# A change to a kernel

A Trainium2 kernel in raw Bass. Each change is traced through the code before it is run; then its result is given, and at the end why.

## The inputs

From the reference program:

~~~python
D_MODEL = 1024
BATCH = 1
SEQ = 256
DEPTH = 1
N_Q_HEADS = 16
N_KV_HEADS = 2
HEAD_DIM = 64
Q_PER_KV = N_Q_HEADS // N_KV_HEADS
WINDOW = 128
BLOCK = 128
ROPE_THETA = 500000.0
ROPE_DIM = HEAD_DIM // 4
ATTN_W = N_Q_HEADS * HEAD_DIM
KV_W = N_KV_HEADS * HEAD_DIM
CONV_CH = D_MODEL
CONV_WIDTH = 31
D_FF = 2816
PLE_DIM = 256
EPS = 1e-6
NEG_INF = -1e30
SPLIT_SIZES = (ATTN_W, KV_W, KV_W, 2 * CONV_CH, 2 * D_MODEL)
D_IN = sum(SPLIT_SIZES)
N_MOD = 9
GLA_HEADS = 4
GLA_DK = D_MODEL // 2
GLA_DV = D_MODEL
GLA_HK = GLA_DK // GLA_HEADS
GLA_HV = GLA_DV // GLA_HEADS
GLA_RANK = 16
GLA_TAU = 16.0
GLA_CHUNK = 64
FOX_HEADS = 16
FOX_HD = D_MODEL // FOX_HEADS
FOX_W = FOX_HEADS * FOX_HD
Q_BLOCK = 128
SPLITS = (GLA_DK, GLA_DK, GLA_DV, GLA_RANK, GLA_DV, FOX_W, FOX_W, FOX_W, FOX_HEADS, D_MODEL, D_MODEL)
IN_COLS = 2 * GLA_DK + 2 * GLA_DV + GLA_RANK + 3 * FOX_W + FOX_HEADS + 2 * D_MODEL
_drawn_inputs = setup_inputs
def setup_inputs(seed=0):
    out = dict(first_inputs(seed))
    for name, value in second_inputs(seed + 1).items():
        if name != "x":
            out[name + "_2"] = value
    return out
def setup_inputs(seed=0):
    import zlib
    import numpy as np
    out = dict(_drawn_inputs(seed))
    spreads = {}
    factors = {'mix_norm': 2.753,
     'q_norm': 8.0,
     'k_norm': 8.0,
     'sinks': 32.934,
     'dw_b': 4.133,
     'conv_ln_g': 3.019,
     'conv_ln_b': 8.0,
     'ffn2_norm': 3.12,
     'ple_gate_norm': 42.515,
     'g_post_2': 12.546,
     'b_a_2': 6.257,
     'b_f_2': 64.0,
     'g_gla_2': 29.6,
     'ple_norm': 6.191,
     'w_pb_2': 4.959}
    for name, (base, spread) in spreads.items():
        noise = np.random.default_rng([zlib.crc32(name.encode()), seed]).standard_normal(out[name].shape)
        drawn = base * np.exp(spread * noise) if base else spread * noise
        out[name] = __import__('jax').numpy.asarray(drawn.astype(out[name].dtype))
    for name, factor in factors.items():
        out[name] = (out[name] * factor).astype(out[name].dtype)
    return out
~~~

## The kernel

This version passes the check below. Parts that the changes do not touch are left out, as marked.

~~~python
from contextlib import ExitStack
import concourse.bass as bass
from concourse import mybir
F32 = mybir.dt.float32
F32R = mybir.dt.float32r
BF16 = mybir.dt.bfloat16
I32 = mybir.dt.int32
ALU = mybir.AluOpType
ACT = mybir.ActivationFunctionType
AX = mybir.AxisListType.X
P = 128
S = 256
T = S // P
D = 1024
KC = D // P
FF = 2816
FC = FF // P
HALF = 256
# ... lines 19 to 24 left out
TAPS = 31
NH = 16
HD = 64
GH = 4
GDK = 128
GDV = 256
LEVELS = [64, 32, 16, 8, 4, 2, 1]
AUG = HD + 2
# ... lines 33 to 38 left out
NROW = len(ROWS)
C_ID, C_ONES, C_TRI, C_D, C_W, C_COS, C_SIN, C_GLA = 0, 128, 256, 384, 512, 640, 656, 672
# ... lines 41 to 62 left out
def two_blocks(nc, A, consts, out):
    ctx = ExitStack()
    with ctx:
# ... lines 66 to 93 left out
        par = keep("par", [P, KC, NROW])
        csil = keep("csil", [P, KC])
# ... lines 96 to 108 left out
        rt = keep("rt", [P, 3, 36])
        rs36 = keep("rs36", [P, 36])
# ... lines 111 to 133 left out
        uT, _, e = place("uT", [P, KC, S + TAPS - 1], F32, e)
# ... lines 135 to 138 left out
        pown, _, e = place("pown", [P, 2, S], F32, e)
# ... lines 140 to 150 left out
        kTz, _, e = place("kTz", [P, 2, 2, S], F32, e)
# ... lines 152 to 156 left out
        grow, _, _ = place("grow", [P, D], F32, B0 + 4096)
        pin, _, _ = place("pin", [P, T, 256], F32, B0 + 12288)
# ... lines 159 to 172 left out
        zt, _, _ = place("zt", [P, T, 512], F32, B0)
# ... lines 174 to 183 left out
        smT, _, e = place("smT", [32, S], F32, e)
# ... lines 185 to 188 left out
        ps = ctx.enter_context(nc.psum_tensor("ps", [P, 8, 512], F32))
        def acc(t, s):
            return ps[:, 2 * t + s, :]
# ... lines 192 to 196 left out
        ident = const[:, C_ID:C_ID + P]
        ones = const[:, C_ONES:C_ONES + P]
        sems = {}
        def sem(name):
            if name not in sems:
                sems[name] = ctx.enter_context(nc.semaphore(name))
            return sems[name]
        units = []
        MIX = [("conv", 0), ("conv", 1), ("qkv", 0), ("qkv", 1), ("qkv", 2), ("conv", 2), ("conv", 3)]
        MIX += [("gate", i) for i in range(4)]
        MIX_AT = {b: p for p, b in enumerate(MIX)}
        NMIX = 4 * len(MIX)
        Q1 = 4 * MIX_AT[("qkv", 2)] + 4
# ... lines 210 to 241 left out
        u_wo = row_units(A["w_out"][0])
# ... lines 243 to 251 left out
        u_mix2 = [M2 + 4, cols_units(w_in2, c2[0], 512)]
# ... lines 253 to 267 left out
        hi_ready, lo_ready, used = sem("w_hi_ready"), sem("w_lo_ready"), sem("unit_used")
# ... lines 269 to 271 left out
            def to(self, n):
                while self.at < min(n + LEAD, NU):
                    self.part(self.at)
                    self.at += 1
# ... lines 276 to 281 left out
        def gain(key, c):
            if key == "f0":
                return gain0[:, c:c + 1]
            r = ROW[SCALE_ROW[key]]
# ... lines 286 to 292 stand in the diff
        POST = {"emb": 0, "f2": 1, "mix2": 2, "f3": 3}
        SKEW = 4
# ... lines 295 to 297 left out
        def turn_to(key, t, c, n=1):
            if group(key) == 4:
                return ps[:, 4 + 2 * t + c // 4, (c % 4) * P:(c % 4 + n) * P]
# ... lines 301 to 307 stand in the diff
        ADA_F = 24
        MOD_AT = {}
        for f in range(3):
            MOD_AT.update({(f"f{f}", 5): (3 * f,), (f"f{f}", 9): (3 * f + 1,), (f"f{f}", UPB + 1): (3 * f + 2,)})
        TURN_BANKS = [4, 6, 5, 7]
# ... lines 313 to 318 stand in the diff
            return OA_BANKS if key == "oa" else ATT_BANKS if key in ("att", "att2") else TURN_BANKS
        block = ctx.enter_context(nc.Block())
# ... lines 321 to 327 left out
        def _(sp):
            def load_unit(u):
                src, nk, n = units[u]
                if u >= RING:
                    sp.wait_ge(used, u - RING + 1)
# ... lines 333 to 352 left out
        def _(pool):
            w_ada = A["w_ada_2"][0].rearrange("(c p) n -> c p n", p=P)
            def load_ada(i0, i1):
                for i in range(i0, i1):
                    m, k = i // KC, i % KC
                    if i >= 3:
                        pool.wait_ge(sem("ada_used"), i - 2)
                    pool.dma_start(ada[:, i % 3, :], w_ada[k, :, m * D:(m + 1) * D]).then_inc(sem(f"ada_landed{i % 3}"), 16)
# ... lines 361 to 382 left out
            for g in range(3):
                pool.dma_start(GT[:, g, :], A["g_post_2"][0, g].partition_broadcast(P)).then_inc(sem("gpost_landed"), 16)
# ... lines 385 to 389 left out
            for g in range(2):
                c = POOL_CH[g]
                for k in range(TAPS):
                    if k == 0:
                        pool.wait_ge(sem("conv_first"), 2 * (g + 1))
                        continue
                    n = (TAPS - 1) * g + k - 1
                    if (g, k) in POOL_OWN:
# ... lines 398 to 407 stand in the diff
                        pool.wait_ge(sem("conv_product"), 2 * fed)
# ... lines 409 to 418 stand in the diff
            pool.wait_ge(sem("x_ready"), 20)
            pool.dma_start(glam[:, :, :], consts[:, C_GLA:NCONST].rearrange("p (m n) -> p m n", n=P)).then_inc(sem("glam_landed"), 16)
            pool.dma_start(ggla[:, :], A["g_gla_2"][0].partition_broadcast(P)).then_inc(sem("glam_landed"), 16)
        @block.scalar
        def _(act):
            def hi_part(u):
                _, nk, n = units[u]
                act.wait_ge(landed[u % RING], need[u])
                act.activation(w_hi[:, u % RING, 0:nk * n], raw[:, u % RING, 0:nk * n], ACT.Copy).then_inc(hi_ready, 1)
            w = Stream(hi_part)
            tables = [0]
            def load_table(f):
                if tables[0] >= 1:
                    act.wait_ge(sem("table_used"), tables[0])
                tables[0] += 1
                act.activation(epsb[:, 1:2], epsb[:, 0:1], f).then_inc(sem("table_used"), 1)
            def square_root(key, dst, src, scale):
                act.activation(dst, src, ACT.Sqrt, scale=scale, bias=epsb[:, 0:1]).then_inc(sem("sqrt_ready"), 1)
# ... lines 437 to 452 left out
            def tile_hi(key, t):
                n = group(key)
                for c in range(0, KC, n):
                    act.wait_ge(sem("turned"), 8 * TURN[key] + 4 * t + (c + n) // 2)
                    dst = a_hi[:, c:c + n, t * P:(t + 1) * P]
                    if key in MODS:
# ... lines 459 to 461 left out
                        for k in range(c, c + n):
                            act.activation(shift[:, k, :], turn_to(key, t, k), ACT.Identity, scale=modA[:, g, k:k + 1], bias=modB[:, g, k:k + 1])                               .then_inc(sem("shifted"), 1)
                        act.wait_ge(sem("shifted"), KC * (T * g + t) + c + n)
                        i = act.activation(dst, shift[:, c:c + n, :], ACT.Copy)
                    elif key in SCALE_ROW:
                        for k in range(c, c + n):
                            i = act.activation(dst[:, k - c, :], turn_to(key, t, k), ACT.Copy, scale=gain(key, k))
                    else:
                        i = act.activation(dst, turn_to(key, t, c, n).rearrange("p (c n) -> p c n", c=n), ACT.Copy)
                    i.then_inc(sem("act_hi"), n // 2)
# ... lines 472 to 479 stand in the diff
                    if key == "f0":
                        i = act.activation(hi[:, c, :], src, ACT.Copy, scale=gain(key, c))
                    else:
                        i = act.activation(hi[:, c, :], src, ACT.Copy)
# ... lines 484 to 490 left out
            def post_and_norm(prev, key, end):
# ... lines 492 to 495 left out
                act.wait_ge(used, end)
# ... lines 497 to 501 left out
            def ffn_part(f):
                up, dn = ffn[f]
                for j in range(UPB):
# ... lines 505 to 511 stand in the diff
                        hidden_hi(f, j - 1)
                    w.to(up + 4 * j + 8)
                    act.wait_ge(used, up + 4 * j + 4)
                    for t in range(T):
                        if j >= 2:
                            act.wait_ge(sem("hid_ready"), f * UPB + j - 1)
                        act.activation(sg[:, j % 2, t, :], acc(t, j % 2)[:, 0:HALF], ACT.Silu,
                                       scale=rstd[:, t:t + 1] if f < 2 else 1.0).then_inc(sem("silu_ready"), 1)
# ... lines 520 to 524 left out
                if f < 3:
                    act.wait_ge(sem("brow_used"), f + 1)
                    act.activation(m_hi[:, :], acc_m[:, (3 * f + 2) % 2, :], ACT.Copy).then_inc(sem("gate_hi"), 1)
# ... lines 528 to 552 left out
                act.wait_ge(sem("uT_ready"), 3 + 2 * g)
# ... lines 554 to 556 left out
            def products(n, g_last=1):
                for _ in range(n):
                    i = made[0]
                    if i == 2 * len(FED) or FED[i // 2][0] > g_last:
                        return
                    g, k = FED[i // 2]
                    if begun[0] == g:
                        first_tap(g)
                        begun[0] += 1
                    c, j = POOL_CH[g] + i % 2, i // 2
                    if i % 2 == 0 and j >= 2:
                        a, b = FED[j - 2]
                        act.wait_ge(sem("pool_step"), (TAPS - 1) * a + b)
                    act.activation(prod[:, j % 2, i % 2, :], uT[:, c, k:k + S], ACT.Copy, scale=par[:, c, k:k + 1]).then_inc(sem("conv_product"), 1)
                    made[0] += 1
            def weigh(i):
# ... lines 573 to 582 left out
                for q in range(nh):
                    act.activation(pr[:, i % 2, q * L:(q + 1) * L], ps[:, 4, q * L:(q + 1) * L], ACT.Exp, bias=s[:, 1, q:q + 1],
                                   scale=qs[:, n, h0 + q:h0 + q + 1], accum_out=s[:, 2, q:q + 1]).then_inc(sem("a1_exp"), 1)
                act.wait_ge(sem("a1_sink"), i + 1)
                act.activation(s[:, 3, 0:nh], s[:, 4, 0:nh], ACT.Exp).then_inc(sem("a1_exp"), 1)
            def take_turned(i):
# ... lines 589 to 591 left out
                act.activation(pt[:, i % 2, :], ps[:, 5, :], ACT.Copy).then_inc(sem("a1_pt"), 1)
            act.dma_start(ident, consts[:, C_ID:C_ID + P]).then_inc(sem("ident_landed"), 16)
# ... lines 594 to 600 stand in the diff
            first_norm()
# ... lines 602 to 635 stand in the diff
                act.wait_ge(used, M1 + slot + 1)
                if p == 0:
                    act.wait_ge(sem("rstd_ready"), NORM["mix"] + 1)
                for t in range(T):
                    r = rstd[:, t:t + 1]
                    if kind == "conv":
                        if j >= 2:
                            act.wait_ge(sem("cub_ready"), j - 1)
                        act.activation(csg[:, j % 2, t, :], acc(t, p % 2)[:, HALF:], ACT.Sigmoid, scale=r).then_inc(sem("csg_ready"), 1)
                        if j == 3 and t == T - 1:
                            load_table(ACT.Exp)
                    elif kind == "qkv":
                        n = 512 if j < 2 else 256
                        act.activation(qkv[:, t, 512 * j:512 * j + n], acc(t, p % 2)[:, 0:n], ACT.Copy, scale=r)
                        n = 512 if j < 2 else 2 * HD
                        act.activation(qsq[:, t, 8 * j:8 * j + n // HD, :].rearrange("p h d -> p (h d)"), acc(t, p % 2)[:, 0:n],
                                       ACT.Square, scale=r).then_inc(sem("mix_evac"), 1)
                    else:
                        act.activation(gates[:, t, 512 * j:512 * j + 512], acc(t, p % 2), ACT.Copy, scale=r).then_inc(sem("mix_evac"), 1)
            act.wait_ge(used, M1 + NMIX)
# ... lines 656 to 662 stand in the diff
                    act.activation(v, v, ACT.Sigmoid).then_inc(sem("gates_ready"), 1)
            load_table(ACT.Sqrt)
# ... lines 665 to 670 left out
            act.activation(lnt[:, 1, :], lnt[:, 0, :], ACT.Sqrt).then_inc(sem("sqrt_ready"), 1)
            load_table(ACT.Silu)
            for c in range(KC):
# ... lines 674 to 676 left out
                act.activation(cf[:, c, :], y[:, c, :], ACT.Silu, scale=par[:, c, g:g + 1], bias=par[:, c, b:b + 1]).then_inc(sem("cf_ready"), 1)
# ... lines 678 to 708 left out
            def between(b):
                if b in (2, 3):
                    act.wait_ge(sem("z_turned"), b - 1)
# ... lines 712 to 723 left out
                if 8 <= b <= 11:
                    act.wait_ge(sem("z_turned"), b - 5)
                    dst = qb if b < 10 else kb
                    for i in range(2):
                        h0 = 8 * (b % 2) + 2 * i
                        act.activation(dst[:, h0:h0 + 2, :].rearrange("p h n -> p (h n)"), ps[0:AUG, 4 + i, :], ACT.Copy)\
                           .then_inc(sem("qkb_act"), 1)
# ... lines 731 to 736 stand in the diff
                    act.activation(dd[:, :, :], dd[:, :, :], ACT.Exp, scale=1.0 / 16.0).then_inc(sem("decay_ready"), 1)
                w.to(u1 + 2)
# ... lines 739 to 753 stand in the diff
                        i = act.activation(ra[:, t, 512 * (b - 5):512 * (b - 4)], src, ACT.Silu)
                    elif b in (7, 8, 9, 10):
                        act.wait_ge(sem("z_turned"), b - 5)
                        i = act.activation(aug[:, t, :, 0:HD], src.rearrange("p (h d) -> p h d", d=HD), ACT.Copy,
                                           scale=HD ** -0.5 if b < 9 else 1.0)
                    else:
                        i = act.activation(vb[:, t, 512 * (b - 11):512 * (b - 10)], src, ACT.Copy)
# ... lines 761 to 766 stand in the diff
                                   ACT.Square, accum_out=ga_ss[:, 0, t * GH + q:t * GH + q + 1]).then_inc(sem("gla_squares"), 1)
            act.wait_ge(sem("gla_squares"), T * GH)
            square_root("gla", ga_ss[:, 3, :], ga_ss[:, 0, :], 1.0 / GDV)
            load_table(ACT.Exp)
            G = u_mix2[13]
            def evict_gates2(b):
                act.wait_ge(used, G + 4 * b + 4)
                for t in range(T):
                    act.activation(gates2[:, t, 512 * b:512 * b + 512], acc(t, b % 2), ACT.Copy).then_inc(sem("gates2_evac"), 1)
# ... lines 776 to 810 left out
        def _(dve):
# ... lines 812 to 822 left out
            def rsqrt(dst, src, scale, tmp, signal=None, count=0):
                v, a = tmp[0], tmp[1]
                then(dve.tensor_scalar(v, src, scale, EPS, ALU.mult, ALU.add))
                then(dve.tensor_scalar(dst.bitcast(I32), v.bitcast(I32), -0.5, 1597463007.0, ALU.mult, ALU.add))
                for n in range(3):
                    then(dve.tensor_tensor(a, dst, dst, ALU.mult))
                    then(dve.scalar_tensor_tensor(a, a, -0.5, v, ALU.mult, ALU.mult))
                    i = dve.scalar_tensor_tensor(dst, a, 1.5, dst, ALU.add, ALU.mult)
                    if n == 2 and signal is not None:
                        i.then_inc(signal, 1)
                        dve.wait_ge(signal, count)
                    else:
                        then(i)
            def inverse_root(key, dst, src, scale, tmp, signal=None, count=0):
                v, a = tmp[0], tmp[1]
                i = dve.tensor_scalar(v, src, scale, EPS, ALU.mult, ALU.add)
                if key == "ln":
                    i.then_inc(sem("var_ready"), 1)
                    dve.wait_ge(sem("var_ready"), 1)
                else:
                    then(i)
                dve.wait_ge(sem("sqrt_ready"), ROOTS.index(key) + 1)
                then(dve.reciprocal(dst, a))
                then(dve.tensor_tensor(a, dst, dst, ALU.mult))
                then(dve.scalar_tensor_tensor(a, a, -0.5, v, ALU.mult, ALU.mult))
                i = dve.scalar_tensor_tensor(dst, a, 1.5, dst, ALU.add, ALU.mult)
                if signal is not None:
                    i.then_inc(signal, 1)
                    dve.wait_ge(signal, count)
                else:
                    then(i)
            def small(r, n=2):
                return [rt[:, 0, 0:n], rt[:, 1, 0:n]]
# ... lines 856 to 915 left out
            def add_to_x(key, factor, t, end=None):
                if t == 0:
                    dve.wait_ge(sem("first_tile"), FIRST_TILE[key])
                else:
                    dve.wait_ge(used, end)
                for n in range(2):
                    c = slice(512 * n, 512 * (n + 1))
                    dve.scalar_tensor_tensor(x[:, t, c], acc(t, n), factor, x[:, t, c], ALU.mult, ALU.add).then_inc(sem("x_ready"), 1)
# ... lines 924 to 929 left out
                tile_lo(key, 1)
                row_scales(key)
# ... lines 932 to 939 stand in the diff
                    if key == "f0":
                        i = dve.scalar_tensor_tensor(lo[:, c, :], src, gain(key, c), hf, ALU.mult, ALU.subtract)
# ... lines 942 to 944 left out
            def ffn_part(f):
# ... lines 946 to 952 stand in the diff
                        hidden_lo(f, j - 1)
                    take_mods(FFN[f], j)
                    if f < 3 and j >= 1:
                        ada_products(ADA_F * f + 2 * (j - 1), 2)
# ... lines 957 to 984 left out
            def ada_products(i0, n):
                for i in range(i0, i0 + n):
                    m, k = i // KC, i % KC
                    dve.wait_ge(sem(f"ada_landed{i % 3}"), 16 * (i // 3 + 1))
                    if k == 0:
# ... lines 990 to 993 left out
                        ins = dve.tensor_scalar(acc_m[:, m % 2, :], ada[:, i % 3, :], csil[:, 0:1], None, ALU.mult)
                    else:
                        dve.wait_ge(sem("ada_used"), i)
                        ins = dve.scalar_tensor_tensor(acc_m[:, m % 2, :], ada[:, i % 3, :], csil[:, k:k + 1], acc_m[:, m % 2, :],
# ... lines 998 to 1064 left out
            def conv(n, limit=2 * TAP2):
                for i in range(tapped[0], min(tapped[0] + n, limit)):
# ... lines 1067 to 1069 left out
                    part = ps[:, 6 + g, (i % 2) * S:(i % 2 + 1) * S]
                    if i % TAP2 == 0:
                        dve.wait_ge(sem("uT_ready"), 2 + 2 * g)
                        if g == 1:
                            dve.wait_ge(sem("qT_ready"), 2)
                    if k == 0:
                        r = ROW[("dw_b", 0)]
                        ins = dve.tensor_scalar(part, src, par[:, c, 0:1], par[:, c, r:r + 1], ALU.mult, ALU.add)
                    else:
                        dve.wait_ge(sem("conv_step"), i - 1)
                        ins = dve.scalar_tensor_tensor(y[:, c, :] if k == TAPS - 1 else part, src, par[:, c, k:k + 1], part, ALU.mult, ALU.add)
# ... lines 1081 to 1113 left out
            dve.memset(uT[:, :, 0:TAPS - 1], 0.0).then_inc(sem("uT_ready"), 1)
            dve.wait_ge(sem("small_landed"), 128)
            for r in (0, HD):
                dve.memset(gqT[r:r + 16, :], 1.0).then_inc(sem("gqT_ready"), 1)
            dve.tensor_scalar(nsink[:, :], sinkb[:, :], -1.0, None, ALU.mult).then_inc(sem("nsink_ready"), 1)
            z = qkv[:, :, 0:18 * HD].rearrange("p t (h d) -> p t h d", d=HD)
            sums36 = rt[:, 2, :].rearrange("p (t h) -> p t h", t=T)
            rs = rs36[:, :].rearrange("p (t h) -> p t h", t=T)
            def sum_heads(j):
                dve.wait_ge(sem("mix_evac"), 2 * (j + 1))
                h = slice(8 * j, 8 * j + (8 if j < 2 else 2))
                dve.tensor_reduce(sums36[:, :, h], qsq[:, :, h, :], AX, ALU.add).then_inc(sem("heads_summed"), 1)
# ... lines 1126 to 1135 stand in the diff
                    dve.tensor_tensor(q[:, :, :, 0:16], q[:, :, :, 0:16],
                                      gq[:, 0:16].unsqueeze(1).unsqueeze(1).to_broadcast([P, T, NH, 16]), ALU.mult)
                    dve.wait_ge(sem("k_scaled"), 1)
                    then(dve.tensor_tensor(kn, kn, gk[:, :].unsqueeze(1).unsqueeze(1).to_broadcast([P, T, 2, HD]), ALU.mult))
                elif part == 3:
                    cos, sin = (const[:, c0:c0 + 8 * T].rearrange("p (t d) -> p t d", t=T).unsqueeze(2).to_broadcast([P, T, 18, 8])
                                for c0 in (C_COS, C_SIN))
                    for n, (half, of) in enumerate([(0, cos), (1, sin), (1, cos), (0, sin)]):
                        dve.tensor_tensor(rope[:, :, n, :, :], z[:, :, :, 8 * half:8 * half + 8], of, ALU.mult).then_inc(sem("rope_made"), 1)
                elif part == 4:
# ... lines 1146 to 1148 left out
                    for t in range(T):
                        dve.tensor_copy(kdup[:, t, :, :, :], z[:, t, NH:, :].unsqueeze(2).to_broadcast([P, 2, 2, HD])).then_inc(sem("qk_ready"), 1)
                elif part == 5:
                    dve.wait_ge(sem("rope_made"), 4)
                    dve.memset(kTz[:, :, :, :], 0.0).then_inc(sem("kTz_cleared"), 1)
            TAPS_IN = {slot: 0 if slot < 7 or 16 <= slot < 26 else 3 if slot < A0 else 4 for slot in range(NMIX)}
            TAPS_IN[13] = 2
            def gated_conv(p):
                j = MIX[p][1]
                for t in range(T):
                    dve.wait_ge(sem("csg_ready"), 2 * j + t + 1)
                    if j >= 2:
                        dve.wait_ge(sem("conv_turned"), j - 1)
                    ins = dve.scalar_tensor_tensor(cub[:, j % 2, t, :], acc(t, p % 2)[:, 0:HALF], rstd[:, t:t + 1],
                                                   csg[:, j % 2, t, :], ALU.mult, ALU.mult)
                ins.then_inc(sem("cub_ready"), 1)
            for slot in range(NMIX):
                p, i = slot // 4, slot % 4
# ... lines 1167 to 1172 stand in the diff
                if 1 <= a <= NG:
                    take_values(a - 1)
                if slot in (13, 17):
                    sum_heads(slot // 4 - 3)
                if Q1 <= slot < Q1 + 7:
# ... lines 1178 to 1190 stand in the diff
                w.to(u_ap + k + 4)
                conv(4)
            conv(2 * TAP2)
# ... lines 1194 to 1197 left out
            for c in range(0, KC, 2):
                v = y[:, c:c + 2, :]
                dve.tensor_tensor(v, v, lnb[:, 0, :].unsqueeze(1).to_broadcast([P, 2, S]), ALU.subtract).then_inc(sem("yc_ready"), 1)
# ... lines 1201 to 1203 left out
            def scaled(c):
                v = y[:, c:c + 2, :]
                dve.tensor_tensor(v, v, lnb[:, 1, :].unsqueeze(1).to_broadcast([P, 2, S]), ALU.mult).then_inc(sem("yn_ready"), 1)
# ... lines 1207 to 1229 left out
            dve.wait_ge(sem("grow_landed"), 16)
# ... lines 1231 to 1254 left out
            def masked(i):
# ... lines 1256 to 1261 left out
                for tile in range(T):
                    src = ps[:, 4 + tile, :].rearrange("p (h n) -> p h n", n=P)
                    if i == 0:
                        ins = dve.tensor_tensor(AT[:, tile, :, :], src, m, ALU.mult)
                    else:
                        then(dve.tensor_tensor(tmp, src, m, ALU.mult))
                        ins = dve.tensor_tensor(AT[:, tile, :, :], AT[:, tile, :, :], tmp, ALU.add)
# ... lines 1269 to 1290 left out
            for b in BLOCKS2:
                u1 = after2(b)
# ... lines 1293 to 1318 left out
                    dve.wait_ge(sem("z_turned"), 2)
# ... lines 1320 to 1323 left out
                if 8 <= b <= 11:
                    dve.wait_ge(sem("z_turned"), b - 5)
# ... lines 1326 to 1332 left out
                if 7 <= b <= 10:
                    dve.wait_ge(sem("z_turned"), b - 5)
                    if b == 7:
                        dve.wait_ge(sem("F_ready"), 1)
                    f = Fc[:, :, 8 * ((b - 7) % 2):8 * ((b - 7) % 2) + 8]
                    one, col, sign = (HD, HD + 1, 1.0) if b < 9 else (HD + 1, HD, -1.0)
# ... lines 1339 to 1344 stand in the diff
                for q in range(GH):
                    c = slice(q * GDV, (q + 1) * GDV)
                    i = dve.scalar_tensor_tensor(va[:, t, c], ps[:, 4 + 2 * t + q // 2, (q % 2) * GDV:(q % 2 + 1) * GDV],
# ... lines 1348 to 1362 stand in the diff
                if step in (OA_AT + 1, OA_AT + 2):
                    turned_lo("oa", b_hi, b_lo, cs=range(4 * (step - OA_AT - 1), 4 * (step - OA_AT)))
# ... lines 1365 to 1367 left out
            dve.wait_ge(used, u_pb)
# ... lines 1369 to 1383 left out
        def _(pe):
            def slot(u, buf, kk, n, c0=0, c1=None):
# ... lines 1386 to 1445 left out
            def first_cols(u0, dst, key, src, turn_at):
                for t in range(T):
                    for i in range(4):
# ... lines 1449 to 1451 left out
                        for kk in range(2):
# ... lines 1453 to 1457 left out
                            ins = pe.matmul(dst(t), a[1], slot(u0 + i, w_hi, kk, 512), start=False, stop=kc == KC - 1)
# ... lines 1459 to 1473 left out
            def busy(n, bank):
                for _ in range(n):
                    pe.matmul(ps[:, bank, :].rearrange("p (h k) -> p h k", k=P), identb[:, :], maskD[:, :].unsqueeze(1).to_broadcast([P, 4, P]),
                              start=True, stop=True, skip_group_check=True)
# ... lines 1478 to 1517 left out
                        pe.wait_ge(sem("pin_landed"), 16)
# ... lines 1519 to 1632 left out
            def k_turn():
                pe.wait_ge(sem("qk_ready"), T)
                for g in range(2):
                    for t in range(T):
# ... lines 1637 to 1649 stand in the diff
                        i_ = pe.transpose(ps[:, Q_BANKS[c], (k % 2) * S + t * P:(k % 2) * S + (t + 1) * P], qkv[:, t, k * P:(k + 1) * P], ident)
# ... lines 1651 to 1653 left out
            pe.transpose(ps[:, 1, 0:KC], grow8[:, :], ident[0:KC, 0:KC]).then_inc(sem("gain0_turned"), 1)
# ... lines 1655 to 1660 left out
            def evacuated(p):
                kind, j = MIX[p]
                if kind == "conv":
                    pe.wait_ge(sem("cub_ready"), j + 1)
                else:
                    pe.wait_ge(sem("mix_evac"), 2 * (j + 1) if kind == "qkv" else 6 + 2 * (j + 1))
            for step in range(NMIX):
# ... lines 1668 to 1675 left out
                if step == A0:
                    pe.wait_ge(sem("qT_ready"), 4)
                    pe.wait_ge(sem("kT_ready"), 4)
# ... lines 1679 to 1689 left out
                if step == 0:
                    first_cols(M1, lambda t: acc(t, 0), "mix", x, 2)
# ... lines 1692 to 1705 stand in the diff
            turn("att", qkv)
            pe.wait_ge(sem("mix_evac"), 14)
            for k in range(KC):
                act_ready("att", k)
                row_unit(u_ap + k, k, KC - 1, a_hi, a_lo)
                if k == KC - 2:
                    pe.wait_ge(sem("conv_step"), TAP2)
                    pe.wait_ge(sem("pool_step"), TAPS - 1)
# ... lines 1714 to 1718 left out
            pe.wait_ge(sem("pool_step"), 2 * (TAPS - 1))
# ... lines 1720 to 1742 left out
            for t in range(T):
                pe.wait_ge(sem("x_ready"), 4 * (NORM["gate"] - 1) + 2 * t + 2)
                for k in range(2):
                    pe.wait_ge(lo_ready, u_pp + k + 1)
                    i = row_half(u_pp + k, k, t, 1, b_hi, b_lo, 0)
                    if t == T - 1:
                        i.then_inc(used, 1)
                if t == 0:
                    turn_tile("gate", x, 1)
# ... lines 1752 to 1763 stand in the diff
                    pe.wait_ge(sem("decayed"), i)
                if i == NSTEP - 1:
                    for q in range(GH):
                        ins = pe.matmul(ps[:, 4, q * P:(q + 1) * P], kd[:, q * S:q * S + P], qd[:, q * S + P:(q + 1) * S], start=True, stop=True)
                else:
                    for tile in range(T):
                        for q in range(GH):
# ... lines 1771 to 1775 left out
                            ins = pe.matmul(ps[:, 4 + tile, q * P:(q + 1) * P], k_, q_, start=True, stop=True)
                ins.then_inc(sem("gla_scores"), 1)
            for b in BLOCKS2:
                u0 = u_mix2[b]
                if b >= 2:
                    pe.wait_ge(sem("mix2_evac"), 4 if b == 2 else 2 * (b - 1))
# ... lines 1782 to 1787 left out
                for i in range(4):
                    col_unit(u0 + i, 2 * i, lambda t: acc(t, b % 2))
                    if b == 2 and i == 0:
                        for t in range(T):
                            ins = pe.transpose(ps[:, 6, 32 * t:32 * t + 32], smT[:, t * P:(t + 1) * P], ident[0:32, 0:32])
# ... lines 1793 to 1795 left out
                    if b in (2, 3):
                        pe.wait_ge(sem("mix2_evac"), 2 * b)
                        if b == 3:
                            pe.wait_ge(sem("qka_ready"), 1)
                        for q in range(GH):
                            for t in range(T):
                                ins = pe.transpose(ps[:, 4 + q // 2, (q % 2) * S + t * P:(q % 2) * S + (t + 1) * P],
                                                   zt[:, t, q * P:(q + 1) * P], ident)
                        ins.then_inc(sem("z_turned"), 1)
                    if b == 2:
                        pe.wait_ge(sem("nf_ready"), 1)
                        for q in range(GH):
                            ins = pe.matmul(ps[:, 6 + q // 2, (q % 2) * S:(q % 2 + 1) * S], wa2[:, q * P:(q + 1) * P], smT[0:16, :],
# ... lines 1809 to 1817 left out
                    if 8 <= b <= 11:
                        pe.wait_ge(sem("mix2_evac"), 2 * b)
# ... lines 1820 to 1827 left out
                        for q in range(8):
                            for t in range(T):
                                ins = pe.transpose(ps[0:AUG, 4 + q // 2, (q % 2) * S + t * P:(q % 2) * S + (t + 1) * P],
                                                   aug[:, t, q, :], ident)
                        ins.then_inc(sem("z_turned"), 1)
# ... lines 1833 to 1842 left out
            for t in range(T):
                for q in range(GH):
                    dst = ps[:, 4 + 2 * t + q // 2, (q % 2) * GDV:(q % 2 + 1) * GDV]
                    v = [va[:, s, q * GDV:(q + 1) * GDV] for s in range(T)]
                    if t == 0:
                        ins = pe.matmul(dst, AT[:, 0, q, :], v[0], start=True, stop=True)
                    else:
                        pe.matmul(dst, AT[:, 2, q, :], v[0], start=True, stop=False)
                        ins = pe.matmul(dst, AT[:, 1, q, :], v[1], start=False, stop=True)
# ... lines 1852 to 1856 left out
                    pe.wait_ge(sem("mix2_evac"), 26)
# ... lines 1858 to 1881 left out
            last_rows(u_pb, KC, a_hi, a_lo, bank=4, late=lambda part: turn_tile("merge2", gates2, 0, 4 * part, 4 * part + 4))
            pe.wait_ge(sem("gated2_a"), 2)
# ... lines 1884 to 1890 stand in the diff
        "dw_w", "dw_b", "conv_ln_g", "conv_ln_b", "conv_proj", "w_out", "ffn2_norm", "ffn2_wgu", "ffn2_wdown",
        "ple_proj", "ple_norm", "ple_gate_norm", "ple_gate_w", "c_2", "w_ada_2", "b_ada_2", "g_pre_2", "g_post_2",
# ... lines 1893 to 1912 left out
~~~

## The check

Each version is built for the chip and then run in the instruction-level simulator with its race detector on. The run must end, and the outputs must be finite and agree with the reference within bounds. A version can fail by a data race, a semaphore race, a deadlock, NaN or inf, wrong values, a read of memory that it has not written, or a refusal by the build. The simulator fills memory that was never written with NaN and refuses most reads of bytes that still belong to an earlier tile. The race detector takes semaphore waits and drains, with what follows from them, as order. Queue order serves between TensorE's matmuls and transposes, except in the row-tile case below; on another engine it does not order a compute instruction's write after an earlier compute instruction's read, whatever the distance. It also counts as data races, when nothing orders them, two engines on one PSUM bank and 32-partition quadrant, reads included; two matmuls from different row tiles of one tiling mode into one bank and quadrant; and two Pool instructions in which different Q7 cores both read or both write the same 16 partitions, the cores being counted from each operand's start partition. A wait on an engine's compute instruction covers its earlier compute instructions. Most reads of SBUF or PSUM bytes last written under another tensor's name are refused, padding included.

## Change 1, to the kernel above

~~~diff
--- before.py
+++ after.py
@@ -286,7 +286,7 @@
             return par[:, c, r:r + 1]
         MODS = {"f2": 0, "mix2": 1, "f3": 2}
         FFN = ["f0", "f1", "f2", "f3"]
-        ROOTS = ["heads", "ln", "f2_1", "f2_post0", "mix2_0", "f2_post1", "mix2_1", "gla",
+        ROOTS = ["ln", "f2_1", "f2_post0", "mix2_0", "f2_post1", "mix2_1", "gla",
                  "mix2_post0", "f3_0", "mix2_post1", "f3_1", "f3_post0", "f3_post1"]
         XQ = 4
         XW = D // XQ
@@ -301,7 +301,8 @@
             return ps[:, 4 + c // 2, (2 * t + c % 2) * P:(2 * t + c % 2 + n) * P]
         POOL_CH = [2, 6]
         VECT_CH = [0, 4]
-        POOL_OWN = {(0, k) for k in range(5, 11)} | {(1, k) for k in range(TAPS) if k % 5 in (2, 4)}
+        LATER = [(0, k) for k in range(14, TAPS)] + [(1, k) for k in range(1, TAPS)]
+        POOL_OWN = {(0, 5), (0, 8), (0, 11)} | set(LATER[2:36:3])
         FED = [(g, k) for g in range(2) for k in range(TAPS) if k > 0 and (g, k) not in POOL_OWN]
         TAP2 = 2 * TAPS
         A0 = NMIX - 13
@@ -313,6 +314,7 @@
         ATT_BANKS = [4, 5, 4, 5]
         OA_BANKS = [6, 7, 6, 7]
         A2, OA_AT = 3, 4
+        UT_BANKS = [4, 5, 5, 5]
         K_BANK, Q_BANKS = 7, [4, 7, 4, 5]
         NSTEP = 2 + len(LEVELS)
         def banks(key):
@@ -398,10 +400,9 @@
                         own += 1
                         v = pown
                         pool.wait_ge(sem("pool_step"), n)
-                        for half in range(2):
-                            pool.tensor_scalar(pown[:, half, :], uT[:, c + half, k:k + S], par[:, c + half, k:k + 1], None, ALU.mult)\
-                                .then_inc(sem("pool_product"), 1)
-                        pool.wait_ge(sem("pool_product"), 2 * own)
+                        pool.tensor_tensor(pown[:, :, :], uT[:, c:c + 2, k:k + S], par[:, c:c + 2, k:k + 1].to_broadcast([P, 2, S]), ALU.mult)\
+                            .then_inc(sem("pool_product"), 1)
+                        pool.wait_ge(sem("pool_product"), own)
                     else:
                         v = prod[:, fed % 2, :, :]
                         fed += 1
@@ -409,10 +410,10 @@
                     if n >= 1 and (g, k) not in POOL_OWN:
                         pool.wait_ge(sem("pool_step"), n)
                     pool.tensor_tensor(y[:, c:c + 2, :], y[:, c:c + 2, :], v[:, :, :], ALU.add).then_inc(sem("pool_step"), 1)
-            load_ada(ADA_F + 3, ADA_F + 9)
             pool.wait_ge(used, u_wo)
             pool.dma_start(pin[:, :, :], A["p"][0, 0].rearrange("(t p) d -> p t d", p=P)).then_inc(sem("pin_landed"), 16)
             pool.dma_start(grow[:, :], A["ple_norm"][0].partition_broadcast(P)).then_inc(sem("grow_landed"), 16)
+            load_ada(ADA_F + 3, ADA_F + 9)
             load_ada(ADA_F + 9, 2 * ADA_F + 3)
             load_brow(2)
             load_ada(2 * ADA_F + 3, 3 * ADA_F)
@@ -472,8 +473,8 @@
             def turned_hi(key, hi=a_hi, units_between=False, cs=range(KC)):
                 k = TURN[key]
                 for c in cs:
-                    if units_between and c % 2 == 0:
-                        w.to(c // 2)
+                    if units_between and c % 2 == 0 and c > 0:
+                        w.to(c // 2 - 2)
                     if c % 2 == 0:
                         act.wait_ge(sem("turned"), 8 * k + c + 2)
                     src = ps[:, banks(key)[c // 2], (c % 2) * S:(c % 2 + 1) * S]
@@ -505,7 +506,7 @@
                     w.to(up + 4 * j + 6)
                     if j == 0 and f < 2:
                         act.wait_ge(sem("rstd_ready"), NORM[FFN[f]] + 1)
-                    if j == 0 and f == 0:
+                    if j == 1 and f == 0:
                         act.wait_ge(sem("par_ready"), 1)
                         act.activation(csil[:, :], par[:, :, ROW[("c_2", 0)]], ACT.Silu).then_inc(sem("csil_ready"), 1)
                     if j >= 1:
@@ -594,7 +595,7 @@
             act.dma_start(grow8[:, :], A["ffn1_norm"][0].rearrange("(c p) -> c p", p=P)).then_inc(sem("gain0_landed"), 16)
             act.dma_start(const[:, P:], consts[:, P:C_GLA]).then_inc(sem("const_landed"), 16)
             act.wait_ge(sem("ident_landed"), 16)
-            act.activation(csil[:, :], ident[:, 0:KC], ACT.Copy)
+            act.activation(csil[:, :], ident[:, 0:KC], ACT.Silu)
             act.wait_ge(sem("gain0_ready"), 1)
             turned_hi("f0", units_between=True)
             w.to(4)
@@ -602,34 +603,31 @@
             ffn_part(0)
             folded_tiles("mix")
             act.wait_ge(sem("eps_ready"), 1)
-            PRODUCTS = {slot: 2 if slot < 16 else 3 for slot in range(11, NMIX) if not 16 <= slot < 26}
+            UT_AT = {4 * MIX_AT[("conv", j)] + (8 if j == 2 else 6): j for j in range(4)}
+            PRODUCTS = {slot: 2 if slot < 16 else 1 if slot < 26 else 3 for slot in range(11, NMIX)}
             for slot in range(NMIX):
                 p, i = slot // 4, slot % 4
                 a = slot - A0
                 if 1 <= a <= NG:
                     take_turned(a - 1)
                 w.to(M1 + slot + 4)
-                if slot == Q1 + 1:
-                    load_table(ACT.Sqrt)
-                if i == 2 and p >= 1 and MIX[p - 1][0] == "conv":
-                    j = MIX[p - 1][1]
+                if slot in UT_AT:
+                    j = UT_AT[slot]
                     act.wait_ge(sem("conv_turned"), j + 1)
-                    act.activation(uT[:, 2 * j:2 * j + 2, TAPS - 1:], ps[:, 4 + j % 2, :].rearrange("p (c n) -> p c n", c=2),
+                    act.activation(uT[:, 2 * j:2 * j + 2, TAPS - 1:], ps[:, UT_BANKS[j], :].rearrange("p (c n) -> p c n", c=2),
                                    ACT.Copy).then_inc(sem("uT_ready"), 1)
                 if A0 - 3 <= slot <= A0:
                     c = slot - A0 + 3
                     act.wait_ge(sem("q_turned"), c + 1)
                     act.wait_ge(sem("gqT_ready"), 2)
+                    if c == 1:
+                        act.wait_ge(sem("cub_ready"), 4)
                     act.activation(qT[:, 2 * c:2 * c + 2, :].rearrange("p c n -> p (c n)"), ps[:, Q_BANKS[c], :], ACT.Copy, scale=gqT)\
                        .then_inc(sem("qT_ready"), 1)
                 if 0 <= a < NG:
                     weigh(a)
                 if slot in PRODUCTS:
                     products(PRODUCTS[slot], 0 if slot < 30 else 1)
-                if slot == Q1 + 1:
-                    act.wait_ge(sem("heads_summed"), 3)
-                    square_root("heads", rt[:, 1, :], rt[:, 2, :], 1.0 / HD)
-                    load_table(ACT.Sigmoid)
                 if i < 3:
                     continue
                 kind, j = MIX[p]
@@ -656,7 +654,7 @@
             turned_hi("att")
             for k in range(KC):
                 w.to(u_ap + k + 4)
-                products(3 if k < KC - 1 else 2 * len(FED))
+                products(2 if k < KC - 1 else 2 * len(FED))
             for half in range(2):
                 for t in range(T):
                     v = gates[:, t, D * half:D * half + D]
@@ -731,6 +729,17 @@
             w.to(M2 + 4)
             for b in BLOCKS2:
                 u1 = after2(b)
+                if b == 1:
+                    act.wait_ge(used, u1)
+                    for t in range(T):
+                        act.activation(zt[:, t, :], acc(t, 1), ACT.Copy, scale=GDK ** -0.5).then_inc(sem("mix2_evac"), 1)
+                    w.to(u1 + 2)
+                    continue
+                if b == 0:
+                    act.wait_ge(used, u1)
+                    act.activation(smT[:, :], ps[0:32, 0, 0:S], ACT.Copy).then_inc(sem("mix2_evac"), 2)
+                    w.to(u1 + 4)
+                    continue
                 if b >= 5:
                     w.to(u1 + 1)
                     act.wait_ge(sem("diff_ready"), b - 4)
@@ -739,15 +748,11 @@
                 between(b)
                 w.to(u1 + 4)
                 act.wait_ge(used, u1)
-                if b == 0:
-                    act.activation(smT[:, :], ps[0:32, 0, 0:S], ACT.Copy).then_inc(sem("mix2_evac"), 2)
-                    continue
                 for t in range(T):
                     src = acc(t, b % 2)
-                    if b in (1, 2):
-                        if b == 2:
-                            act.wait_ge(sem("z_turned"), 1)
-                        i = act.activation(zt[:, t, :], src, ACT.Copy, scale=GDK ** -0.5 if b == 1 else 1.0)
+                    if b == 2:
+                        act.wait_ge(sem("z_turned"), 1)
+                        i = act.activation(zt[:, t, :], src, ACT.Copy)
                     elif b in (3, 4):
                         i = act.activation(va[:, t, 512 * (b - 3):512 * (b - 2)], src, ACT.Copy)
                     elif b in (5, 6):
@@ -761,6 +766,8 @@
                     i.then_inc(sem("mix2_evac"), 1)
             load_table(ACT.Sqrt)
             for t in range(T):
+                if t == 1:
+                    w.to(u_mix2[13] + 5)
                 act.wait_ge(sem("gla_out"), t + 1)
                 for q in range(GH):
                     act.activation((qd, kd)[t][:, q * GDV:(q + 1) * GDV], ps[:, 4 + 2 * t + q // 2, (q % 2) * GDV:(q % 2 + 1) * GDV],
@@ -932,8 +939,8 @@
             def turned_lo(key, hi=a_hi, lo=a_lo, units_between=False, cs=range(KC)):
                 k = TURN[key]
                 for c in cs:
-                    if units_between and c % 2 == 0:
-                        w.to(c // 2)
+                    if units_between and c % 2 == 0 and c > 0:
+                        w.to(c // 2 - 2)
                     dve.wait_ge(sem("act_hi"), 8 * k + c // 2 * 2 + 2)
                     src = ps[:, banks(key)[c // 2], (c % 2) * S:(c % 2 + 1) * S]
                     hf = hi[:, c, :].bitcast(F32)
@@ -946,7 +953,7 @@
                 up, dn = ffn[f]
                 for j in range(UPB):
                     w.to(up + 4 * j + 6)
-                    if f == 0 and j == 0:
+                    if f == 0 and j == 1:
                         dve.wait_ge(sem("par_turned"), 1)
                         dve.tensor_copy(par[:, :, :].rearrange("p c r -> p (c r)"), ps[:, 7, 0:KC * NROW]).then_inc(sem("par_ready"), 1)
                     if j >= 1:
@@ -1126,10 +1133,11 @@
                 dve.wait_ge(sem("heads_summed"), j + 1)
             def shape_heads(part):
                 q, kn = z[:, :, 0:NH, :], z[:, :, NH:, :]
-                if part == 1:
+                if part == 0:
                     sum_heads(2)
+                elif part == 1:
+                    rsqrt(rs36[:, :], rt[:, 2, :], 1.0 / HD, small(rt, 36))
                 elif part == 2:
-                    inverse_root("heads", rs36[:, :], rt[:, 2, :], 1.0 / HD, small(rt, 36))
                     dve.tensor_scalar(qs[:, :, :], rs[:, :, 0:NH], HD ** -0.5, None, ALU.mult).then_inc(sem("qs_ready"), 1)
                     dve.tensor_scalar(nqs[:, :, :], rs[:, :, 0:NH], -HD ** -0.5, None, ALU.mult).then_inc(sem("qs_ready"), 1)
                     dve.tensor_tensor(kn, kn, rs[:, :, NH:].unsqueeze(3).to_broadcast([P, T, 2, HD]), ALU.mult).then_inc(sem("k_scaled"), 1)
@@ -1167,6 +1175,13 @@
                 a = slot - A0
                 if 0 <= a < NG:
                     heaviest(a)
+                if slot == A0 - 3:
+                    dve.wait_ge(sem("k_turned"), 1)
+                    dve.wait_ge(sem("kTz_cleared"), 1)
+                    for g in range(2):
+                        for half in range(2):
+                            r = slice(half * HD, (half + 1) * HD)
+                            dve.tensor_copy(kTz[r, g, half, :], ps[r, K_BANK, g * S:(g + 1) * S]).then_inc(sem("kT_ready"), 1)
                 if i == 0 and p > 0 and MIX[p - 1][0] == "conv":
                     gated_conv(p - 1)
                 w.to(M1 + slot + 4)
@@ -1178,13 +1193,6 @@
                     shape_heads(slot - Q1)
                 if i == 1:
                     take_mods("mix", p)
-                if slot == A0 - 3:
-                    dve.wait_ge(sem("k_turned"), 1)
-                    dve.wait_ge(sem("kTz_cleared"), 1)
-                    for g in range(2):
-                        for half in range(2):
-                            r = slice(half * HD, (half + 1) * HD)
-                            dve.tensor_copy(kTz[r, g, half, :], ps[r, K_BANK, g * S:(g + 1) * S]).then_inc(sem("kT_ready"), 1)
                 conv(TAPS_IN[slot], TAP2 if slot <= 30 else 2 * TAP2)
             turned_lo("att")
             for k in range(KC):
@@ -1339,6 +1347,7 @@
                     dve.memset(aug[:, :, :, one], 1.0).then_inc(sem("aug_ready"), 1)
                     dve.tensor_scalar(aug[:, :, :, col], f, sign, None, ALU.mult).then_inc(sem("aug_ready"), 1)
             masked(NSTEP - 1)
+            w.to(u_mix2[13] + 5)
             dve.wait_ge(sem("gla_squares"), T * GH)
             inverse_root("gla", ga_ss[:, 1, :], ga_ss[:, 0, :], 1.0 / GDV, [ga_ss[:, 2, :], ga_ss[:, 3, :]])
             for t in range(T):
@@ -1348,15 +1357,18 @@
                                                  ga_ss[:, 1, t * GH + q:t * GH + q + 1], ggla[:, c], ALU.mult, ALU.mult)
                 i.then_inc(sem("gla_taken"), 1)
             dve.wait_ge(sem("gla_taken"), T)
-            for n in range(2):
+            def gate_gla(n):
                 for t in range(T):
                     c = slice(512 * n, 512 * (n + 1))
                     dve.tensor_tensor(va[:, t, c], va[:, t, c], ra[:, t, c], ALU.mult).then_inc(sem("h_ready"), 1)
+            gate_gla(0)
             G = u_mix2[13]
             for step in range(16):
                 a = step - A2
                 if 0 <= a < NG:
                     heaviest2(a)
+                if step == A2:
+                    gate_gla(1)
                 w.to(G + step + 4)
                 if 1 <= a <= NG:
                     take_values2(a - 1)
@@ -1637,13 +1649,11 @@
                         i_ = pe.transpose(ps[:, K_BANK, g * S + t * P:g * S + (t + 1) * P], kdup[:, t, g, :, :].rearrange("p a d -> p (a d)"), ident)
                 i_.then_inc(sem("k_turned"), 1)
             def q_turn(c):
-                if c == 0:
-                    pe.wait_ge(sem("uT_ready"), 4)
-                elif c == 1:
+                if c == 1:
                     pe.wait_ge(sem("kT_ready"), 4)
                 elif c == 2:
                     pe.wait_ge(sem("qT_ready"), 1)
-                else:
+                elif c == 3:
                     pe.wait_ge(sem("uT_ready"), 5)
                 for k in range(2 * c, 2 * c + 2):
                     for t in range(T):
@@ -1692,14 +1702,14 @@
                 if p == 0:
                     continue
                 col_unit(M1 + step, 2 * i, lambda t: acc(t, p % 2), midway=midway)
-                if i == 1 and p >= 1 and MIX[p - 1][0] == "conv":
+                if p >= 1 and MIX[p - 1][0] == "conv" and i == (3 if MIX[p - 1][1] == 2 else 1):
                     j = MIX[p - 1][1]
                     pe.wait_ge(sem("cub_ready"), j + 1)
                     if j >= 2:
-                        pe.wait_ge(sem("uT_ready"), j)
+                        pe.wait_ge(sem("uT_ready"), j + 1)
                     for c in range(2):
                         for t in range(T):
-                            ins = pe.transpose(ps[:, 4 + j % 2, c * S + t * P:c * S + (t + 1) * P],
+                            ins = pe.transpose(ps[:, UT_BANKS[j], c * S + t * P:c * S + (t + 1) * P],
                                                cub[:, j % 2, t, c * P:(c + 1) * P], ident)
                     ins.then_inc(sem("conv_turned"), 1)
             pe.wait_ge(sem("a1_evict"), NG)
@@ -1752,12 +1762,12 @@
             first_rows(u_pg, "gate", None, KC, a_hi, a_lo, bank=4, all_of=True)
             last_rows(u_pg, KC, a_hi, a_lo, bank=4)
             pe.wait_ge(sem("emb_ready"), T)
-            busy(7, 0)
+            busy(20, 0)
             pe.wait_ge(sem("gate_ready"), T)
             turn_tile("f2", h, 0)
             ffn_part(2)
             pe.wait_ge(sem("mod_taken"), 9)
-            busy(7, 7)
+            busy(13, 7)
             turn_tile("mix2", h, 0)
             def gla_scores(i):
                 if i >= 1:
@@ -1884,7 +1894,7 @@
             first_rows(u_wo2, "merge2", gates2, KC, a_hi, a_lo)
             tile_ready("merge2", 1, KC - 1)
             last_rows(u_wo2, KC, a_hi, a_lo)
-            busy(7, 7)
+            busy(18, 7)
             turn_tile("f3", h, 0)
             ffn_part(3)
 _INS = ["x", "p", "ffn1_norm", "ffn1_wgu", "ffn1_wdown", "mix_norm", "w_in", "q_norm", "k_norm", "sinks", "attn_proj",
~~~

### Trace

1. Hunks in order.
 - ROOTS loses "heads"; every `sqrt_ready` index drops by one.
 - POOL_OWN is redrawn through LATER; FED follows.
 - UT_BANKS = [4, 5, 5, 5] is new.
 - Pool makes `pown` with one `tensor_tensor`; `pool_product` counts by one.
 - `load_ada(27, 33)` moves behind the `pin` and `grow` loads.
 - `turned_hi`/`turned_lo` run `w.to(c // 2 - 2)` for c > 0.
 - `par` and `csil` move from j 0 to j 1 of FFN 0; an early `csil` write becomes Silu.
 - Act mix loop: UT_AT, PRODUCTS, a `cub_ready` wait, no heads root; 2 products per `u_ap` unit.
 - Act mix2: blocks 0 and 1 get own branches; `w.to(u_mix2[13] + 5)` on Act and DVE around the GLA output.
 - DVE: heads by `rsqrt`; the kTz copies go earlier in slot 28; `gate_gla(1)` goes to step A2.
 - PE: `q_turn(0)` loses its wait; the conv 2 turn goes to i == 3; larger `busy` counts.

2. ROOTS. Act's heads increment and DVE's `inverse_root("heads", ...)` vanish together. The reader waits on `ROOTS.index(key) + 1`, so "ln" waits for 1, which the `lnt` Sqrt now makes first. Both removed `load_table` calls are counted through `tables[0]`, so `table_used` stays consistent. Closed.

3. Heads. Slot Q1 = 20 now runs `sum_heads(2)`, waiting for `mix_evac` 6, which Act reaches at slot 19. Slot 21 runs `rsqrt(rs36, rt[:, 2, :], 1/64, ...)`; `sum_heads` ends with `dve.wait_ge(sem("heads_summed"), j + 1)`, so the sums are complete. The temporaries are `rt[:, 0, 0:36]` and `rt[:, 1, 0:36]`, disjoint from the sums. Three Newton rounds of y(1.5 - 0.5vy²) after the bit estimate reach about float32 precision, and each write passes through `then`. `rs` is ready before part 2 at slot 22. Closed.

4. POOL_OWN. LATER holds 17 + 30 = 47 pairs. `LATER[2:36:3]` takes 12: (0,16), (0,19), (0,22), (0,25), (0,28), (1,1), (1,4) up to (1,19). With three more there are 15 own taps and 45 fed, of which 22 are in g 0. Does (1,1) as the first step of g 1 lose its order? Pool first waits for `conv_first` 4; Act's `first_tap(1)` follows its `uT_ready` 5 wait, so channels 6 and 7 are written. Then n = 30 and `pool_step` 30 frees `pown`. Closed by those two waits.

5. Products. Act waits for `(TAPS - 1) * a + b`, exactly the count after the add that used `prod[:, j % 2]`, whatever the FED set. Slots 11-15 make 10, 16-25 make 10, 26-29 make 12: 32 of g 0's 44. Slot 30 onwards adds 3 each, so g 1 begins at slot 34, after the uT write at slot 30. By slot 43 the count is 74; the last 16 fall in the `u_ap` loop, whose final call takes all that remain. An odd count per slot is harmless since `made[0]` persists. Closed.

6. Pool operand. `par[:, c:c + 2, k:k + 1].to_broadcast([P, 2, S])` is [128, 2, 256] with a zero last step, matching `uT[:, c:c + 2, k:k + S]` and `pown`. All lie in SBUF, which the Trainium skill's GPSIMD page requires. `wait_ge(pool_product, own)` matches one increment per own tap and separates the write from the add. The operands start at one partition, so each core keeps its own 16. Closed.

7. conv turns. UT_AT = {6: 0, 10: 1, 28: 2, 30: 3}. PE turns conv 2 at step 27 and conv 3 at step 29. Bank 5 holds conv 1, 2 and 3. Conv 2 waits for `uT_ready` 3, made when conv 1 was copied out; conv 3 waits for 4, made by Act at slot 28 after `conv_turned` 3. `q_turn(3)`, also bank 5, still waits for 5. The chain is free of a cycle: step 27, slot 28, step 29, slot 30.

8. `q_turn(0)` writes bank 4 with no `uT_ready` wait. Who read bank 4 last? Act's conv 0 copy at slot 6. PE passes `mix_evac` 2, made by Act at slot 11, before reusing the accumulator, if `evacuated` is called as its definition suggests; a wait on an engine's compute instruction covers its earlier compute instructions, so slot 6 is covered long before these turns. Conv 2 has left bank 4. The call line is left out. `q_turn(2)` keeps its `qT_ready` 1 wait.

9. kTz copies. At slot 28 DVE now copies kT before `gated_conv(6)`. Formerly `kT_ready` implied that the gated conv had read its inputs; Act's qT write for c 1 leaned on that, and the new `act.wait_ge(sem("cub_ready"), 4)` restores it. Cycle? `cub_ready` 4 needs `k_turned`, `csg_ready` 8 from Act slot 27 and `conv_turned` 2. Act at slot 28 needs `q_turned` 1. Neither needs slot 29. The call to `k_turn` is left out; placed after the step 29 conv turn it would hang. Since `q_turn(1)` needs `kT_ready` 4 and Act wants it at slot 29, an earlier place is expected. Bank 7 then passes to `conv` g 1 behind `qT_ready` 2. No fault shown.

10. FFN 0. `par` is copied from bank 7 at j 1, before `hidden_lo(0, 0)`; Act waits for it before `hidden_hi(0, 0)`. The wait at DVE's copy itself is for `par_turned` alone; no cycle is shown. Visible readers of `csil` come in `ada_products` from j >= 1, after the copy. Which bank the first hidden turns use is left out. The Silu on `ident` follows `ident_landed`. Closed as far as printed.

11. `pin` and `grow` formerly loaded after `ada_used` 30, in f 1; now only `used >= u_wo` guards them. The bytes B0+4096..8192 and B0+12288..14336 belonged to mix tensors. Does any engine still read these then? The placements are left out. The explicit `used` wait was redundant behind the old ada loads, which suggests that it names the true last reader, but that is not shown. For deadlock: PE reaches `u_wo` without ada 27, first needed at j 2 of f 1. Open only as to overlap.

12. mix2 blocks. `u_mix2` begins `[M2 + 4, cols_units(...)]`, so block 1 appears to use M2..M2+3 and run first. `w.to(M2 + 4)` already supplies those before `wait_ge(used, u1)`. After it `w.to(u1 + 2)` leaves the units through at least M2+5 supplied, covering the 32-column block if it is one or two units. Each block gives 2 to `mix2_evac`, meeting PE's 4 for b == 2. The visible `between` tests skip 0 and 1. Closed for the printed part.

13. GLA. `w.to(G + 5)` on both engines needs ring slots freed by PE. DVE has finished `masked(NSTEP - 1)`, so PE's GLA matmuls can proceed and all units below G can be used. RING and LEAD are left out. `gate_gla(0)` gives `h_ready` 2 and step 3 the other 2, after `heaviest2(0)`. The "oa" halves are read out at steps 5 and 6, columns 0-511 first, so their turns fit that order. A wait by PE for all `h_ready` before its first scores would hang, but that line is left out. `gate_gla(1)` itself follows `gla_taken` T.

14. Rest. `w.to(-1)`, `w.to(0)`, `w.to(1)` merely delay units, and `w.to(4)` follows. `busy` repeats whole-bank matmuls into the same banks with start=True, and TensorE order serves between them.

15. Weighing. No printed line breaks an order, a count or an operand rule. The riskiest new access is `q_turn(0)` into bank 4 beside the conv 2 copy, closed by UT_BANKS[2] = 5 and the earlier `mix_evac` waits. Remaining doubts are the overlap of the earlier `pin` load (a race) and the unseen `h_ready` wait (a hang). The forecast is a pass.

Verdict before the run: it passes the check (chance of passing: 69 in 100).

### Result

The version passed the check.

## Why change 1 passed

A near version failed with a data race:

~~~text
RaceCondition: Single-core race (core 0)
WRITE(qT_106) without proper synchronization with prior op READ(csg_99) which is DVE instruction #295, but this WRITE is only synchronized with DVE instructions through #294.
Prior Instruction I-4303 : DVE TensorScalarPtr wait:S[conv_turned]>=2 out=[dt.float32@cub_100_set+512:[[1024, 128], [1, 256]]] in=[dt.float32@ps_set:[[4096, 128], [1, 256]], dt.float32@rstd_77_set:[[2, 128], [1, 1]], dt.float32@csg_99_set+512:[[1024, 128], [1, 256]]] op0=AluOpType.mult reverse0=False op1=AluOpType.mult reverse1=False apply_transpose=False is_tensor_scalar_addr=False is_scalar_tensor_tensor=True is_tensor_tensor_scan=False negate_second_output=False 
[cut]
~~~

From that version to this one (the hunks that bear on the fault; 5 others are left out):

~~~diff
--- before.py
+++ after.py
@@ -617,4 +621,6 @@
                     act.wait_ge(sem("q_turned"), c + 1)
                     act.wait_ge(sem("gqT_ready"), 2)
+                    if c == 1:
+                        act.wait_ge(sem("cub_ready"), 4)
                     act.activation(qT[:, 2 * c:2 * c + 2, :].rearrange("p c n -> p (c n)"), ps[:, Q_BANKS[c], :], ACT.Copy, scale=gqT)\
                        .then_inc(sem("qT_ready"), 1)
~~~

The place most easily broken is Act's `qT` write, over bytes that DVE's last gated conv reads as `csg`. Before the change, slot 28 ran `gated_conv(6)` and then the `kTz` copies. `kT_ready` 4 therefore covered the gated conv, and reached Act for c 1 through PE's wait in `q_turn(1)` and then `q_turned` 2.

Change 1 puts the copies first, so `kT_ready` no longer covers those reads. The near version already had that order but lacked `if c == 1:` with `act.wait_ge(sem("cub_ready"), 4)`.

Its message names WRITE(qT_106) against READ(csg_99) in DVE #295, ordered only through #294. I-4303 waits `conv_turned` >= 2 and writes `cub_100` at +512, which is `gated_conv` with j = 3, t = 0; #294 is likely the last `kTz` copy. The slice of `qT` is cut from the message, so c 1 is inferred from the added wait.

`cub_ready` 4 is incremented by the t = 1 instruction of that gated conv. The deciding rule is the check's: semaphore waits count as order, and a wait on an engine's compute instruction covers its earlier compute instructions, t = 0 included. The placements of `qT` and `csg` are left out; the message shows that they share bytes.

The trace in hindsight. Step 9 decided it: `kT_ready` had implied the gated conv's reads, and `cub_ready` 4 "restores it". The near run confirms that cause.

Step 11 is false in "now only `used >= u_wo` guards them": before those loads the Pool queue has also waited `pool_step` 59, at tap (1, 30).

Other counts recompute: 15 own and 45 fed taps, 22 in g 0, 74 products by slot 43, UT_AT {6, 10, 28, 30}.

Steps 8, 9, 10, 11, 12 and 13 rest partly on left-out lines: the `evacuated` and `k_turn` calls, hidden-turn banks, placements, unit order, and PE's `h_ready` wait. The pass settles the `pin` overlap and the possible hangs for the simulator only; a chip was not run.

To carry over. When a block that signals a semaphore moves ahead of another on the same engine, list the waits that had covered the passed-over block through that signal, and check that each dependent overwrite is still ordered behind that block by some wait or an explicit drain.
